# Layer-norm epilogue: the low-half split of x shared between VectorE and GpSimd, with its hand-off to the matmuls

A Trainium2 kernel in raw Bass, reviewed for correctness before it was run.

## The reference

~~~python
import math
import jax
import jax.numpy as jnp
from jax import lax
import numpy as np
D_MODEL = 2048
BATCH = 1
SEQ = 256
DEPTH = 2
CHUNK = 64
N_A_LAYERS = DEPTH // 2
N_B_LAYERS = DEPTH - N_A_LAYERS
MEM_LEN = 256
MEM_HEADS = 4
MEM_WIDTH = D_MODEL // 4
MEM_HEAD_DIM = MEM_WIDTH // MEM_HEADS
MAIN_WIDTH = D_MODEL - MEM_WIDTH
SSM_HEAD_DIM = 64
SSM_HEADS = MAIN_WIDTH // SSM_HEAD_DIM
SSM_GROUPS = 4
SSM_STATE = 128
CONV_WIDTH = 4
SSM_CONV_DIM = MAIN_WIDTH + 2 * SSM_GROUPS * SSM_STATE
IN_A_WIDTH = MAIN_WIDTH + SSM_CONV_DIM + SSM_HEADS + MEM_WIDTH
DT_MIN = 1e-3
DT_MAX = 1e-1
ATTN_HEAD_DIM = 64
ATTN_HEADS = MAIN_WIDTH // ATTN_HEAD_DIM
KV_HEADS = 4
WINDOW = 128
WINDOW_CHUNKS = WINDOW // CHUNK
ROPE_THETA = 10000.0
IN_B_WIDTH = MAIN_WIDTH + MEM_WIDTH
KV_WIDTH = 2 * KV_HEADS * ATTN_HEAD_DIM
PEER_HEADS = 8
PEER_KEYS = 128
PEER_EXPERTS = PEER_KEYS * PEER_KEYS
PEER_QUERY_DIM = 128
PEER_TOPK = 16
PEER_BLOCK = 128
DEEPNORM_ALPHA = (2.0 * DEPTH) ** 0.25
DEEPNORM_BETA = (8.0 * DEPTH) ** -0.25
LN_EPS = 1e-5
RMS_EPS = 1e-5
kernel_name = 'hybrid_ssd_swa_peer_yoco_block'
def layer_norm(x, g, b):
    xf = x.astype(jnp.float32)
    mu = jnp.mean(xf, axis=-1, keepdims=True)
    var = jnp.mean(jnp.square(xf - mu), axis=-1, keepdims=True)
    return ((xf - mu) * lax.rsqrt(var + LN_EPS) * g.astype(jnp.float32) + b.astype(jnp.float32)).astype(x.dtype)
def grouped_rms_norm(y, g):
    b, s, w = y.shape
    yg = y.reshape(b, s, SSM_GROUPS, w // SSM_GROUPS)
    yg = yg * lax.rsqrt(jnp.mean(jnp.square(yg), axis=-1, keepdims=True) + RMS_EPS)
    return yg.reshape(b, s, w) * g.astype(jnp.float32)
def rope_tables(positions, dim):
    inv = 1.0 / (ROPE_THETA ** (jnp.arange(0, dim, 2, dtype=jnp.float32) / dim))
    ang = positions.astype(jnp.float32)[..., None] * inv
    return jnp.cos(ang), jnp.sin(ang)
def apply_rope(t, cos, sin):
    t1, t2 = jnp.split(t, 2, axis=-1)
    c = cos[:, :, None, :].astype(t.dtype)
    s = sin[:, :, None, :].astype(t.dtype)
    return jnp.concatenate([t1 * c - t2 * s, t1 * s + t2 * c], axis=-1)
def causal_depthwise_conv(u, w, bias):
    ch = u.shape[-1]
    out = lax.conv_general_dilated(u, w[:, None, :].astype(u.dtype), window_strides=(1,),
                                   padding=[(CONV_WIDTH - 1, 0)],
                                   dimension_numbers=('NWC', 'WIO', 'NWC'),
                                   feature_group_count=ch)
    return out + bias.astype(u.dtype)
def ssd_chunked(xs, dt, a, bm, cm):
    b, s, h, p = xs.shape
    nc = s // CHUNK
    r = h // SSM_GROUPS
    f32 = jnp.float32
    xdt = (xs.astype(f32) * dt[..., None]).reshape(b, nc, CHUNK, SSM_GROUPS, r, p)
    a_dt = (dt * a).reshape(b, nc, CHUNK, SSM_GROUPS, r)
    a_cs = jnp.cumsum(a_dt, axis=2)
    bc = bm.astype(f32).reshape(b, nc, CHUNK, SSM_GROUPS, SSM_STATE)
    cc = cm.astype(f32).reshape(b, nc, CHUNK, SSM_GROUPS, SSM_STATE)
    seg = a_cs[:, :, :, None] - a_cs[:, :, None, :]
    tri = jnp.tril(jnp.ones((CHUNK, CHUNK), dtype=bool))[None, None, :, :, None, None]
    l_dec = jnp.exp(jnp.where(tri, seg, -jnp.inf))
    cb = jnp.einsum('bclgn,bcsgn->bclsg', cc, bc)
    y_diag = jnp.einsum('bclsg,bclsgr,bcsgrp->bclgrp', cb, l_dec, xdt)
    decay_states = jnp.exp(a_cs[:, :, -1:] - a_cs)
    states = jnp.einsum('bclgn,bclgr,bclgrp->bcgrpn', bc, decay_states, xdt)
    chunk_decay = jnp.exp(a_cs[:, :, -1])
    def step(hst, inp):
        st, dec = inp
        return dec[..., None, None] * hst + st, hst
    init = jnp.zeros((b, SSM_GROUPS, r, p, SSM_STATE), f32)
    _, prev = lax.scan(step, init, (jnp.swapaxes(states, 0, 1), jnp.swapaxes(chunk_decay, 0, 1)))
    prev = jnp.swapaxes(prev, 0, 1)
    y_off = jnp.einsum('bclgn,bcgrpn,bclgr->bclgrp', cc, prev, jnp.exp(a_cs))
    return (y_diag + y_off).reshape(b, s, h, p)
def mamba2_mixer(z, xbc, dt_raw, conv_w, conv_b, dt_bias, a_log, d_skip, norm_g):
    b, s, _ = z.shape
    f32 = jnp.float32
    xbc = jax.nn.silu(causal_depthwise_conv(xbc, conv_w, conv_b))
    xs = xbc[..., :MAIN_WIDTH].reshape(b, s, SSM_HEADS, SSM_HEAD_DIM)
    bm = xbc[..., MAIN_WIDTH:MAIN_WIDTH + SSM_GROUPS * SSM_STATE].reshape(b, s, SSM_GROUPS, SSM_STATE)
    cm = xbc[..., MAIN_WIDTH + SSM_GROUPS * SSM_STATE:].reshape(b, s, SSM_GROUPS, SSM_STATE)
    dt = jax.nn.softplus(dt_raw.astype(f32) + dt_bias.astype(f32))
    a = -jnp.exp(a_log.astype(f32))
    y = ssd_chunked(xs, dt, a, bm, cm)
    y = y + xs.astype(f32) * d_skip.astype(f32)[:, None]
    y = y.reshape(b, s, MAIN_WIDTH) * jax.nn.silu(z.astype(f32))
    return grouped_rms_norm(y, norm_g).astype(z.dtype)
def chunk_band(t):
    b, s, kh, d = t.shape
    nc = s // CHUNK
    tc = t.reshape(b, nc, CHUNK, kh, d)
    tp = jnp.pad(tc, ((0, 0), (WINDOW_CHUNKS - 1, 0), (0, 0), (0, 0), (0, 0)))
    return jnp.concatenate([tp[:, i:i + nc] for i in range(WINDOW_CHUNKS)], axis=2)
def sliding_window_attention(q, k_band, v_band, band_valid, sinks):
    b, s, h, d = q.shape
    nc = s // CHUNK
    grp = h // KV_HEADS
    qc = q.reshape(b, nc, CHUNK, KV_HEADS, grp, d)
    sc = jnp.einsum('bclkgd,bcwkd->bckglw', qc, k_band).astype(jnp.float32) * (d ** -0.5)
    sc = jnp.where(band_valid[None, :, None, None, None, :], sc, -jnp.inf)
    sink = jnp.broadcast_to(sinks.astype(jnp.float32).reshape(1, 1, KV_HEADS, grp, 1, 1),
                            (b, nc, KV_HEADS, grp, CHUNK, 1))
    probs = jax.nn.softmax(jnp.concatenate([sc, sink], axis=-1), axis=-1)[..., :-1]
    out = jnp.einsum('bckglw,bcwkd->bclkgd', probs.astype(v_band.dtype), v_band)
    return out.reshape(b, s, h * d)
def memory_attention(mq, mem, w_mem_kv):
    b, s, _ = mq.shape
    m = mem.shape[1]
    q = mq.reshape(b, s, MEM_HEADS, MEM_HEAD_DIM)
    kv = mem @ w_mem_kv
    k = kv[..., :MEM_WIDTH].reshape(b, m, MEM_HEADS, MEM_HEAD_DIM)
    v = kv[..., MEM_WIDTH:].reshape(b, m, MEM_HEADS, MEM_HEAD_DIM)
    sc = jnp.einsum('bshd,bmhd->bhsm', q, k).astype(jnp.float32) * (MEM_HEAD_DIM ** -0.5)
    probs = jax.nn.softmax(sc, axis=-1)
    return jnp.einsum('bhsm,bmhd->bshd', probs.astype(v.dtype), v).reshape(b, s, MEM_WIDTH)
def peer_ffn(x, wq, subkeys, u, v):
    b, s, dm = x.shape
    q = (x @ wq).reshape(b, s, PEER_HEADS, 2, PEER_QUERY_DIM // 2)
    sc = jnp.einsum('bshtd,htkd->bshtk', q, subkeys).astype(jnp.float32)
    top_s, top_i = lax.top_k(sc, PEER_TOPK)
    cand = top_s[..., 0, :, None] + top_s[..., 1, None, :]
    cand = cand.reshape(b, s, PEER_HEADS, PEER_TOPK * PEER_TOPK)
    best_s, best_c = lax.top_k(cand, PEER_TOPK)
    i1 = jnp.take_along_axis(top_i[..., 0, :], best_c // PEER_TOPK, axis=-1)
    i2 = jnp.take_along_axis(top_i[..., 1, :], best_c % PEER_TOPK, axis=-1)
    idx = i1 * PEER_KEYS + i2
    gate = jax.nn.softmax(best_s, axis=-1).astype(x.dtype)
    n_tok = b * s
    nsel = PEER_HEADS * PEER_TOPK
    xt = x.reshape(n_tok // PEER_BLOCK, PEER_BLOCK, dm)
    it = idx.reshape(n_tok // PEER_BLOCK, PEER_BLOCK, nsel)
    gt = gate.reshape(n_tok // PEER_BLOCK, PEER_BLOCK, nsel)
    def block(args):
        xb, ib, gb = args
        hid = jnp.einsum('td,tkd->tk', xb, u[ib])
        act = jax.nn.gelu(hid, approximate=False) * gb
        return jnp.einsum('tk,tkd->td', act, v[ib])
    out = lax.map(block, (xt, it, gt))
    return out.reshape(b, s, dm)
def setup_inputs(seed: int = 0) -> dict:
    key = jax.random.key(seed)
    ks = jax.random.split(key, 24)
    f32 = jnp.float32
    nrm = lambda k, shp, sc: jax.random.normal(k, shp, f32) * sc
    x = nrm(ks[0], (BATCH, SEQ, D_MODEL), 1.0)
    mem = nrm(ks[1], (BATCH, MEM_LEN, D_MODEL), 1.0)
    positions = jnp.broadcast_to(jnp.arange(SEQ, dtype=jnp.int32)[None, :], (BATCH, SEQ))
    w_in_a = nrm(ks[2], (N_A_LAYERS, D_MODEL, IN_A_WIDTH), D_MODEL ** -0.5)
    conv_w = nrm(ks[3], (N_A_LAYERS, CONV_WIDTH, SSM_CONV_DIM), CONV_WIDTH ** -0.5)
    conv_b = nrm(ks[4], (N_A_LAYERS, SSM_CONV_DIM), 0.01)
    uu = jax.random.uniform(ks[5], (N_A_LAYERS, SSM_HEADS), f32)
    dt0 = jnp.exp(uu * (math.log(DT_MAX) - math.log(DT_MIN)) + math.log(DT_MIN))
    dt_bias = dt0 + jnp.log(-jnp.expm1(-dt0))
    a_log = jnp.log(jax.random.uniform(ks[6], (N_A_LAYERS, SSM_HEADS), f32, minval=1.0, maxval=16.0))
    d_skip = 1.0 + nrm(ks[7], (N_A_LAYERS, SSM_HEADS), 0.1)
    ssm_norm_g = 1.0 + nrm(ks[8], (N_A_LAYERS, MAIN_WIDTH), 0.02)
    w_kv_shared = nrm(ks[9], (D_MODEL, KV_WIDTH), D_MODEL ** -0.5)
    w_in_b = nrm(ks[10], (N_B_LAYERS, D_MODEL, IN_B_WIDTH), D_MODEL ** -0.5)
    attn_sinks = nrm(ks[11], (N_B_LAYERS, ATTN_HEADS), 0.5)
    w_mem_kv = nrm(ks[12], (DEPTH, D_MODEL, 2 * MEM_WIDTH), D_MODEL ** -0.5)
    w_out = nrm(ks[13], (DEPTH, D_MODEL, D_MODEL), DEEPNORM_BETA * D_MODEL ** -0.5)
    ln_g = 1.0 + nrm(ks[14], (DEPTH, 2, D_MODEL), 0.02)
    ln_b = nrm(ks[15], (DEPTH, 2, D_MODEL), 0.02)
    peer_wq = nrm(ks[16], (DEPTH, D_MODEL, PEER_HEADS * PEER_QUERY_DIM), D_MODEL ** -0.5)
    peer_subkeys = nrm(ks[17], (DEPTH, PEER_HEADS, 2, PEER_KEYS, PEER_QUERY_DIM // 2), (PEER_QUERY_DIM // 2) ** -0.5)
    peer_u = nrm(ks[18], (DEPTH, PEER_EXPERTS, D_MODEL), D_MODEL ** -0.5)
    peer_v = nrm(ks[19], (DEPTH, PEER_EXPERTS, D_MODEL), DEEPNORM_BETA)
    return {'x': x, 'mem': mem, 'positions': positions, 'w_in_a': w_in_a, 'conv_w': conv_w,
            'conv_b': conv_b, 'dt_bias': dt_bias, 'a_log': a_log, 'd_skip': d_skip,
            'ssm_norm_g': ssm_norm_g, 'w_kv_shared': w_kv_shared, 'w_in_b': w_in_b,
            'attn_sinks': attn_sinks, 'w_mem_kv': w_mem_kv, 'w_out': w_out, 'ln_g': ln_g,
            'ln_b': ln_b, 'peer_wq': peer_wq, 'peer_subkeys': peer_subkeys, 'peer_u': peer_u,
            'peer_v': peer_v}
def reference(x, mem, positions, w_in_a, conv_w, conv_b, dt_bias, a_log, d_skip, ssm_norm_g,
              w_kv_shared, w_in_b, attn_sinks, w_mem_kv, w_out, ln_g, ln_b, peer_wq,
              peer_subkeys, peer_u, peer_v):
    b, s, _ = x.shape
    nc = s // CHUNK
    cos, sin = rope_tables(positions, ATTN_HEAD_DIM)
    slot_chunk = jnp.arange(WINDOW) // CHUNK - (WINDOW_CHUNKS - 1)
    band_valid = (jnp.arange(nc)[:, None] + slot_chunk[None, :]) >= 0
    k_band = None
    v_band = None
    o_z = MAIN_WIDTH
    o_c = o_z + SSM_CONV_DIM
    o_d = o_c + SSM_HEADS
    for l in range(DEPTH):
        if l < N_A_LAYERS:
            i = l
            proj = x @ w_in_a[i]
            main = mamba2_mixer(proj[..., :o_z], proj[..., o_z:o_c], proj[..., o_c:o_d],
                                conv_w[i], conv_b[i], dt_bias[i], a_log[i], d_skip[i], ssm_norm_g[i])
            mq = proj[..., o_d:]
        else:
            j = l - N_A_LAYERS
            if j == 0:
                kv = x @ w_kv_shared
                k = apply_rope(kv[..., :KV_WIDTH // 2].reshape(b, s, KV_HEADS, ATTN_HEAD_DIM), cos, sin)
                v = kv[..., KV_WIDTH // 2:].reshape(b, s, KV_HEADS, ATTN_HEAD_DIM)
                k_band = chunk_band(k)
                v_band = chunk_band(v)
            proj = x @ w_in_b[j]
            q = apply_rope(proj[..., :MAIN_WIDTH].reshape(b, s, ATTN_HEADS, ATTN_HEAD_DIM), cos, sin)
            main = sliding_window_attention(q, k_band, v_band, band_valid, attn_sinks[j])
            mq = proj[..., MAIN_WIDTH:]
        mem_out = memory_attention(mq, mem, w_mem_kv[l])
        mixed = jnp.concatenate([main, mem_out], axis=-1) @ w_out[l]
        x = layer_norm(DEEPNORM_ALPHA * x + mixed, ln_g[l, 0], ln_b[l, 0])
        ffn = peer_ffn(x, peer_wq[l], peer_subkeys[l], peer_u[l], peer_v[l])
        x = layer_norm(DEEPNORM_ALPHA * x + ffn, ln_g[l, 1], ln_b[l, 1])
    return x
_drawn_inputs = setup_inputs
def setup_inputs(seed=0):
    import zlib
    import numpy as np
    out = dict(_drawn_inputs(seed))
    spreads = {}
    factors = {'attn_sinks': 8.0}
    for name, (base, spread) in spreads.items():
        noise = np.random.default_rng([zlib.crc32(name.encode()), seed]).standard_normal(out[name].shape)
        drawn = base * np.exp(spread * noise) if base else spread * noise
        out[name] = jnp.asarray(drawn.astype(out[name].dtype))
    for name, factor in factors.items():
        out[name] = (out[name] * factor).astype(out[name].dtype)
    return out
~~~

## The kernel before

This version passed the check below.

Parts that the change does not touch are left out, as marked.

~~~python
import itertools
import concourse.bass as bass
from concourse import mybir
F32 = mybir.dt.float32
F32R = mybir.dt.float32r
U32 = mybir.dt.uint32
I32 = mybir.dt.int32
BF16 = mybir.dt.bfloat16
ALU = mybir.AluOpType
ACT = mybir.ActivationFunctionType
AX = mybir.AxisListType
P = 128
TOK = 256
NT = TOK // P
D = 2048
KC = D // P
PC = D // 2
RING = 4
RAW_SLABS = 3
ARENA = 30720
QX = 4
CQ = KC // QX
AHEAD = 3
MEM_HEADS, MEM_D = 4, 128
MAIN = 1536
MC = MAIN // P
GROUPS = 4
GC = MC // GROUPS
SSM_HEADS = 24
CONV_W = 4
XBC_C = 20
ATT_HEADS = 24
KV_HEADS = 4
PEER_H = 8
KEYS = 128
TOPK = 16
UNITS = NT * PEER_H
PITCH = TOK + 4
LPAD = CONV_W - 1
ALPHA = 4.0 ** 0.25
EPS = 1e-5
NEG = -3.0e38
MASKED = -1.0e30
S_MEM, S_INA, S_OUT, S_WQ, S_EXP, S_INB = 16, 36, KC, PEER_H, KEYS, 20
P_MEM = 0
P_INA = P_MEM + 2 * S_MEM
# ... lines 47 to 50 left out
P_INB = P_V0 + 2 * S_EXP
# ... lines 52 to 55 left out
P_END = P_V1 + 2 * S_EXP
T_MEM = 0
T_INA = T_MEM + S_MEM
T_WQ0 = T_INA + S_INA
T_U0 = T_WQ0 + S_WQ
T_INB = T_U0 + S_EXP
T_WQ1 = T_INB + S_INB
T_U1 = T_WQ1 + S_WQ
R_SINK, R_DTB, R_ALOG, R_END = 0, 24, 48, 72
C_CONVW = R_END
C_CONVB = C_CONVW + XBC_C * CONV_W
C_DSKIP = C_CONVB + XBC_C
C_NORMG = C_DSKIP + MC
C_LN = C_NORMG + MC
C_FREQ = C_LN + 4 * 2 * KC
C_COLS = C_FREQ + 1
R_EPS = C_COLS
PAR = R_EPS + 2
K_IDENT, K_IOTA, K_TRI, K_STRICT = 0, 128, 256, 384
K_ROT, K_DUP, K_MASK = 512, 640, 896
K_COLS = K_MASK + 512
NS = 64
ND = TOK - NS
PAIRS = PEER_H * TOPK // 2
SLOTS = 2
BODY = 4
TRIPS_E = S_EXP // BODY
HEAD_TRIPS = 16
REP_TRIP = 5
WIDE = 8
SPREAD0, SPREAD_END = HEAD_TRIPS * BODY // WIDE, S_EXP // WIDE
QUADS = ND // 4
Q_TRIP = QUADS // (SPREAD_END - SPREAD0)
Q_PIECE = (2, 4, 7, 10, 12, 15)
DOT_PIECE = (2, 5, 8, 10, 13, 15)
GATE_SLAB = tuple(p // 2 - 1 for p in Q_PIECE)
HOUT = 2
STORE_LAG = 4
KEPT = HEAD_TRIPS * BODY
assert Q_TRIP == len(Q_PIECE) and QUADS * 4 == ND
WQ_LOWS = 5
UNIT_FILL = ([("L", "", "L", "", "L", "L", "")] * 2 + [("L", "L", "L", "", "L", "L", "")]
             + [("L", "L", "L", "L", "L", "L", "")] * 7 + [("LL", "LL", "LL", "LL", "LDL", "LL", "DL")]
             + [("LDLL", "", "LDLL", "L", "LDLL", "L", "L")] * 4 + [("LDLL", "", "LLL", "L", "LDLL", "L", "L")])
UNIT_TAIL = ("L", "L", "L", "L", "L", "", "")
assert WQ_LOWS + "".join(map("".join, UNIT_FILL)).count("L") == 2 * S_WQ - AHEAD + 2 * (HEAD_TRIPS - 1) * BODY
assert "".join(map("".join, UNIT_FILL)).count("D") + len(DOT_PIECE) * (SPREAD_END - SPREAD0) == PAIRS
ACC_FROM, ACC_TO = 2, 119
NORM_BANKS = 7
XN_PARTS = ((0, 1), (1, 2), (2, 4))
LATE, SEEN = TOK - 64, TOK - 64 + P
LATE_SINK, EARLY_SINK = 0, SEEN + 1
LATE_AT, EARLY_AT = 1, 1 + LATE
SLAB_TRIG, SLAB_VTR, SLAB_SIN, SLAB_ROPE, SLAB_KDUP = 2, 4, 4, 5, 7
SLAB_GROUP = 8
A_MEM, A_Z = XBC_C, XBC_C + MEM_HEADS
A_PLAIN = 12
A_EXP, A_ADT, A_CS, A_CB, A_XST, A_GROUP, A_SILU = 4, 9, 12, 22, 24, 27, 30
ROPES = 2 + MC
ROT_BANK = (2, 3, 7)
Q_MEM, Q_SWA = 4, 8
# ... lines 117 to 140 left out
def build(nc, dram):
    ctxs = []
    def sem(name):
        c = nc.semaphore(name)
# ... lines 145 to 157 left out
    xx = sb("xx", [P, KC, 2, TOK], F32R)
    xh, xl = xx[:, :, 0, :], xx[:, :, 1, :]
    raw = sb("raw", [P, RAW_SLABS, 2 * PC], F32)
    wh = sb("wh", [P, RING, PC], F32R)
# ... lines 162 to 194 left out
    psc = nc.psum_tensor("ps", [P, 8, 512], F32)
# ... lines 196 to 233 left out
    xn = A(0, NT, D)
    xt = A(4096, KC, TOK)
    lnst = A(20200, NT, 4, 6)
    lnmv = A(20300, NT, 8)
    qt = A(8192, PEER_H, TOK)
    subk = A(10240, PEER_H, KEYS)
    sc = A(12288, UNITS, 2, KEYS)
    sw = A(16384, 2, 2, KEYS)
    top_v = A(16896, 2, TOPK)
    top_i = A(16928, 2, TOPK, dt=U32)
    top_f = A(16960, 2, TOPK)
    cand = A(16992, 2, TOPK, TOPK)
    best_v = A(17504, TOPK)
    best_i = A(17520, 3, TOPK, dt=U32)
    best_f = A(17568, 2, TOPK)
    pick = A(17600, 2 * TOPK, TOPK)
    sel = A(18112, 3, UNITS * TOPK)
    gsm = A(18880, 2, UNITS)
    gsm_s = par[:, R_EPS + 1:R_EPS + 2]
    rep = A(18944, P)
    idx_f = A(19072, P)
    h_kept = A(0, KEPT, ND)
    gate_of = A(KEPT * ND, S_EXP - KEPT, ND)
    gbuf = [A(S_EXP * ND + j * D, D) for j in range(SLOTS)]
    xrep = A(S_EXP * ND + SLOTS * D, D)
    vacc, y_tile, low_t = xrep, xrep, gbuf[0]
    gate_s = sel_t[:, 0, 0:PAIRS]
    gate_t = par[:, R_DTB:R_DTB + ND]
    raw_full = [sem(f"raw_full{j}") for j in range(RAW_SLABS)]
    half_in = sem("half_in")
    hi_ready, lo_ready, piece_used = sem("hi_ready"), sem("lo_ready"), sem("piece_used")
    evac_done, cross_out, fold_done = sem("evac_done"), sem("cross_out"), sem("fold_done")
    consts_in, l0_in, subk_in, l1_in = (sem(n) for n in ("consts_in", "l0_in", "subk_in", "l1_in"))
    memx_in = [sem(f"memx_in{q}") for q in range(QX)]
    eps_set, ident_loaded = sem("eps_set"), sem("ident_loaded")
    xh_ready, x_ready = sem("xh_ready"), sem("x_ready")
    vtr_ready, vn_ready, spill_done = sem("vtr_ready"), sem("vn_ready"), sem("spill_done")
    conv_done, silu_done = sem("conv_done"), sem("silu_done")
    dt_ready, dtx_ready, dte_ready, dtl_in, dtl_ready = (
        sem(n) for n in ("dt_ready", "dtx_ready", "dte_ready", "dtl_in", "dtl_ready"))
    adt_ready, cs_ready, cs_evac = sem("adt_ready"), sem("cs_ready"), sem("cs_evac")
    cb_ready, cbm_ready = sem("cb_ready"), sem("cbm_ready")
    cbo_ready = sem("cbo_ready")
    xst_ready, xdt_ready = sem("xst_ready"), sem("xdt_ready")
    row_ready, ex_ready, m_ready = (sem(n) for n in ("row_ready", "ex_ready", "m_ready"))
    dtwh_ready, dtw_ready = sem("dtwh_ready"), sem("dtw_ready")
    dtc_ready, dtc_evac = sem("dtc_ready"), sem("dtc_evac")
    adth_ready, adtr_ready = sem("adth_ready"), sem("adtr_ready")
    y_ready, y_done = sem("y_ready"), sem("y_done")
    ysq_ready, ms_ready, rms_ready, cat_ready = (sem(n) for n in ("ysq_ready", "ms_ready", "rms_ready", "cat_ready"))
    s_ready, negm_ready, p_ready, pn_ready = (sem(n) for n in ("s_ready", "negm_ready", "p_ready", "pn_ready"))
    pt_ready, pt_evac, o_ready, o_evac = (sem(n) for n in ("pt_ready", "pt_evac", "o_ready", "o_evac"))
    acth_ready, actl_ready, act_ready = sem("acth_ready"), sem("actl_ready"), sem("act_ready")
    ident_ready = sem("ident_ready")
    bank_ready = sem("bank_ready")
    var_ready, std_ready, rstd_ready = sem("var_ready"), sem("std_ready"), sem("rstd_ready")
    xn0_ready, xn1_ready = sem("xn0_ready"), sem("xn1_ready")
    xtr_ready, xta_ready = sem("xtr_ready"), sem("xta_ready")
    xtd_ready = sem("xtd_ready")
    sc_ready, sc_evac = sem("sc_ready"), sem("sc_evac")
    gd_ready, ge_ready, sel_ready, selt_ready, selt_evac = (
        sem(n) for n in ("gd_ready", "ge_ready", "sel_ready", "selt_ready", "selt_evac"))
    onehot_ready, hot_ready, g_ready, g_evac, g_mul = (
        sem(n) for n in ("onehot_ready", "hot_ready", "g_ready", "g_evac", "g_mul"))
    h_stored = [sem(f"h_stored{j}") for j in range(HOUT)]
    h_loaded = [sem(f"h_loaded{j}") for j in range(BODY)]
    trig_in, trig_ready, cossin_ready = sem("trig_in"), sem("trig_ready"), sem("cossin_ready")
    rot_ready, rope_done, kdup_ready, kdup_evac = (sem(n) for n in ("rot_ready", "rope_done", "kdup_ready", "kdup_evac"))
    vtr1_ready, vn1_ready = sem("vtr1_ready"), sem("vn1_ready")
    out_done = sem("out_done")
    xr_ready, xr_evac = sem("xr_ready"), sem("xr_evac")
    sidx_ready, rep_ready, idx_ready = sem("sidx_ready"), sem("rep_ready"), sem("idx_ready")
    gath_in = [sem(f"gath_in{j}") for j in range(SLOTS)]
    slot_free, vacc_ready = sem("slot_free"), sem("vacc_ready")
    gs_ready, hid_ready, hidg_ready = sem("gs_ready"), sem("hid_ready"), sem("hidg_ready")
    low_moved, up_moved = sem("low_moved"), sem("up_moved")
    dup_ready, xz_ready = sem("dup_ready"), sem("xz_ready")
    act_own, dve_own, dve_settled = sem("act_own"), sem("dve_own"), sem("dve_settled")
    w_in, u_in, v_in = dram["w"], dram["u"], dram["v"]
    u_rows, v_rows = dram["urows"], dram["v"].rearrange("c p d -> (c p) d")
    h_dram, spill = dram["h"], dram["spill"]
    ATT = [[(0, m) for m in range(2)], [(0, m) for m in range(2)] + [(1, c) for c in range(MC)]]
    ATT0 = [0, 2]
    def both_heads(s):
        return ssb[:, s, :, :].rearrange("p (a b) c -> p a (b c)", a=2)
    def normalised(layer, g):
        return sum(2 if swa else 1 for swa, _ in (ATT[0] + ATT[1])[:ATT0[layer] + g + 1])
    def with_sink(s, u):
        r, late = u // 2, u % 2
        return both_heads(s)[:, r, LATE_SINK:EARLY_AT] if late else both_heads(s)[:, r, EARLY_AT:EARLY_SINK + 1]
    def raw_piece(p):
        return raw[:, p // 2 % RAW_SLABS, p % 2 * PC:(p % 2 + 1) * PC]
    block_cm = nc.Block()
    block = block_cm.__enter__()
    @block.sync
    def _(sp):
        def slab(src, p):
            n = p // 2
            if n >= RAW_SLABS:
                sp.wait_ge(lo_ready, 2 * (n - RAW_SLABS) + 2)
            sp.dma_start(raw[:, n % RAW_SLABS, :], src).then_inc(raw_full[n % RAW_SLABS], 16)
        def stream(row0, p0, n):
            for k in range(n):
                slab(w_in[row0 + k, :, :], p0 + 2 * k)
        def queries(layer, row, p0):
            stream(row, p0, RAW_SLABS)
            sp.wait_ge(x_ready, QX * (3 if layer == 0 else 5))
            sp.dma_start(subk[:, :, :], dram["subk"][layer, :, :, :]).then_inc(subk_in, 16)
            sp.dma_start(rep, dram["rep"]).then_inc(subk_in, 16)
            stream(row + RAW_SLABS, p0 + 2 * RAW_SLABS, S_WQ - RAW_SLABS)
        def load_x(name, q):
            sp.dma_start(in_raw[:, q * CQ:(q + 1) * CQ, :], dram[name][:, q * CQ:(q + 1) * CQ, :])\
                .then_inc(memx_in[q], 16)
        load_x("memT", 0)
        sp.dma_start(raw[:, 0, 0:PC], w_in[0, :, 0:PC]).then_inc(raw_full[0], 16)
# ... lines 349 to 359 left out
        stream(2, 4, S_MEM // 2 - 2)
        for q in range(QX):
            sp.wait_ge(x_ready, q + 1)
            load_x("xT", q)
        stream(S_MEM // 2, S_MEM, S_MEM // 2)
# ... lines 365 to 398 left out
        stream(row_inb, P_INB, 2 * BODY // 2)
        sp.wait_ge(x_ready, QX * 4)
        sp.dma_start(rcon, dram["rcon"]).then_inc(l1_in, 16)
        sp.dma_start(posi, dram["pos"].partition_broadcast(P)).then_inc(l1_in, 16)
# ... lines 403 to 407 left out
        experts(1, P_U1, P_V1)
        for q in range(QX):
            sp.wait_ge(xta_ready, 3 * 8 + 2 * (q + 1))
            sp.wait_ge(xtd_ready, 3 * 8 + 2 * (q + 1))
            sp.dma_start(dram["out"][:, q * CQ:(q + 1) * CQ, :], xt[:, q * CQ:(q + 1) * CQ, :]).then_inc(out_done, 16)
        sp.wait_ge(out_done, 16 * QX)
    @block.scalar
    def _(act):
# ... lines 416 to 458 left out
        def high_quarter(n, q):
            act.wait_ge(memx_in[q], 16 * (n + 1))
            nc.scalar.activation(xh[:, q * CQ:(q + 1) * CQ, :], in_raw[:, q * CQ:(q + 1) * CQ, :],
                                 ACT.Copy).then_inc(xh_ready, 1)
        def exps(layer, k):
            g = ATT0[layer] + k
# ... lines 465 to 492 left out
        def norm(n, p_end, p_next):
            if n < 3:
                hi(p_next, 0)
            for q in range(QX) if n % 2 else ():
                act.wait_ge(bank_ready, NORM_BANKS * n + 2 * q + 1)
                nc.scalar.activation(y_tile[NS:P, q * 512:(q + 1) * 512], ps[0:NS, q, :], ACT.Copy).then_inc(up_moved, 1)
# ... lines 499 to 509 left out
            if n < 3:
                hi(p_next + 2, 2)
            for q in range(QX):
                b = 2 * q
                act.wait_ge(xtr_ready, 8 * n + b + 1)
                for c in (2 * b, 2 * b + 1):
                    gain, shift = C_LN + 2 * n * KC + c, C_LN + (2 * n + 1) * KC + c
                    nc.scalar.activation(xt[:, c, :], ps[:, b, (c % 2) * TOK:(c % 2 + 1) * TOK], ACT.Identity,
                                         bias=par[:, shift:shift + 1], scale=par[:, gain:gain + 1])\
                        .then_inc(xta_ready, 1)
                if n < 3:
                    act.wait_ge(xta_ready, 8 * n + 2 * (q + 1))
                    act.wait_ge(xtd_ready, 8 * n + 2 * (q + 1))
                    nc.scalar.activation(xh[:, q * CQ:(q + 1) * CQ, :], xt[:, q * CQ:(q + 1) * CQ, :],
                                         ACT.Copy).then_inc(xh_ready, 1)
        def scores_out(layer, h):
            act.wait_ge(sc_ready, PEER_H * layer + h + 1)
# ... lines 527 to 756 left out
    def _(pe):
# ... lines 758 to 763 left out
        def slab_t(piece, slab, par_, s4, first=False, x_from=None, then=None, lone=False, t0=0, side_t0=None):
# ... lines 765 to 769 left out
            for e in range(2):
                j = (2 * s4 + e) % RING
                pe.wait_ge(lo_ready, piece + (e + 1))
                for k in range(KC // 2):
                    kc = e * (KC // 2) + k
                    if x_from is not None and kc % CQ == 0:
                        pe.wait_ge(x_ready, x_from + kc // CQ + 1)
                    w_hi, w_lo = (w[:, j, k * P:(k + 1) * P] for w in (wh, wl))
                    mm(both, w_hi, xx[:, kc, :, t0:], kc == 0, False, skip_group_check=True)
                    last = mm(side, w_lo, xh[:, kc, t0:], False, kc == KC - 1, skip_group_check=True)
                last.then_inc(piece_used, 1)
                if e == 0 and not lone:
# ... lines 782 to 784 left out
        def t_stage(p0, t0, n, x_count, closed=True, second=None):
            lead = t0 == 0
            for s in range(2):
                if lead and s == 1:
                    pe.wait_ge(ident_ready, 1)
                slab_t(p0 + 2 * s, t0 + s, s, s, first=lead, x_from=QX * (x_count - 1) if s == 0 else None,
                       lone=s == 0, then=second if s else None)
            with pe.Fori(1, n // 2) as i:
# ... lines 793 to 840 left out
        def inject(bank):
            t = bank // 4
            for k in range(4):
                out = ps[:, bank, k * P:(k + 1) * P]
                x_h, x_l = (x[:, bank % 4 * 4 + k, t * P:(t + 1) * P] for x in (xh, xl))
                mm(out, x_h, ident_r, k == 0, False, skip_group_check=True)
                mm(out, x_l, ident_r, False, False, skip_group_check=True)
# ... lines 848 to 912 left out
        def to_dims(n):
            for b in range(8):
                for k, (first, _) in enumerate(XN_PARTS):
                    if b == first:
                        pe.wait_ge(xn0_ready, len(XN_PARTS) * n + k + 1)
# ... lines 918 to 930 left out
        def swa_scores(c, bank):
            kv = 2 * c // (ATT_HEADS // KV_HEADS)
            (q0, k0), (q1, k1) = ((proj1[rows, Q_SWA + c, :], kdup[rows, kv, :]) for rows in (slice(0, 64), slice(64, P)))
            mm(ps[:, bank, 0:LATE], q0[:, P:TOK], k0[:, TOK - LATE:TOK], True, True)
            mm(ps[:, bank + 1, 0:LATE], q1[:, P:TOK], k1[:, TOK - LATE:TOK], True, True)
# ... lines 936 to 954 left out
        def outs(layer, k, bank, free):
# ... lines 956 to 960 left out
            if swa:
                kv = 2 * c // (ATT_HEADS // KV_HEADS)
                of = slice(kv * 64, kv * 64 + 64)
                p0, p1 = pt[:, g % 2, 0, :], pt[:, g % 2, 1, :]
                o0, o1 = ps[0:64, bank, 0:TOK], ps[64:P, bank, 0:TOK]
# ... lines 966 to 978 left out
        def scores(layer, h, t0):
# ... lines 980 to 984 left out
            for t in range(NT):
                for half in range(2):
                    rows = slice(64 * half, 64 * half + 64)
                    last = mm(ps[:, 2 + 2 * (h % 3) + half, t * P:(t + 1) * P],
                              qt[rows, h, t * P:(t + 1) * P], subk[rows, h, :], True, True)
            last.then_inc(sc_ready, 1)
        def queries(layer, p0, t0, x_count):
            for k in range(S_WQ):
                def then(e, k=k):
                    if e and k:
                        scores(layer, k - 1, t0)
                slab_t(p0 + 2 * k, t0 + k, k % 2, k, x_from=QX * (x_count - 1) if k == 0 else None, then=then,
                       lone=k == 0)
        def experts(layer, u0, v0, t0):
# ... lines 999 to 1024 left out
            for b in range(4):
                for c in range(4):
                    for r in range(2):
                        last = mm(ps[r * NS:(r + 1) * NS, 2 + b, c * P:(c + 1) * P], xt[:, 4 * b + c, 0:NS], ident,
                                  True, True)
                last.then_inc(xr_ready, 1)
# ... lines 1031 to 1063 left out
        for c in range(KC):
            if c % CQ == 0:
                pe.wait_ge(x_ready, QX + c // CQ + 1)
            w = dtw_f[:, c * 2 * SSM_HEADS:c * 2 * SSM_HEADS + P]
            mm(ps[:, 6, 0:TOK], w, xh[:, c, :], c == 0, False)
            last = mm(ps[:, 6, 0:TOK], w, xl[:, c, :], False, c == KC - 1)
            if c == CQ - 1:
                fold(T_MEM + S_MEM - 1, 1)
        last.then_inc(dtc_ready, 1)
# ... lines 1073 to 1208 left out
                mem_scores(1, g, bank)
            else:
                pe.wait_ge(rope_done, g + 1)
                swa_scores(g - 2, bank)
        for k in range(S_INB):
            g = k - SLAB_GROUP
            def then(e, k=k, g=g):
                if e == 0 and g == 1:
                    pe.wait_ge(kdup_evac, KV_HEADS // 2)
                    pe.wait_ge(vn1_ready, 2)
                if e == 0 and g >= 1:
                    turns(1, g - 1)
                if e == 0 and g >= 0:
                    group_scores(g, 2)
                if e == 1:
                    if g >= 1:
                        outs(1, g - 1, 6, n0 + g - 1)
                    beside_inb(k)
            slab_t(P_INB + 2 * k, T_INB + k, k % 2, k, x_from=3 * QX if k == 0 else None, then=then, lone=k == 0)
        g = S_INB - SLAB_GROUP
        fold(T_INB + S_INB - 1, 1)
        turns(1, g - 1)
        group_scores(g, 2)
        outs(1, g - 1, 6, n0 + g - 1)
        beside_inb(S_INB)
        pe.wait_ge(evac_done, T_INB + S_INB)
        pe.wait_ge(rope_done, g + 2)
        swa_scores(g - 1, 0)
        pe.wait_ge(negm_ready, n0 + g + 1)
        inject(2)
        inject(3)
        turns(1, g)
        outs(1, g, 6, n0 + g)
        pe.wait_ge(negm_ready, n0 + g + 2)
        inject(0)
        inject(1)
        turns(1, g + 1)
        outs(1, g + 1, 7, n0 + g)
        inject(4)
        inject(5)
        pe.wait_ge(o_evac, n0 + g + 1)
        inject(6)
        pe.wait_ge(o_evac, 16)
        inject(7)
        n_stage(2, P_OUT1, S_OUT + S_EXP, S_OUT, injected=True)
        to_dims(2)
        queries(1, P_WQ1, T_WQ1, 5)
        experts(1, P_U1, P_V1, T_U1)
        to_dims(3)
    @block.gpsimd
    def _(pool):
        def gather(rows_of, n, j):
            if n >= SLOTS:
                pool.wait_ge(slot_free, n - (SLOTS - 1))
            pool.indirect_dma_start(out=gbuf[n % SLOTS], out_offset=None, in_=rows_of,
                                    in_offset=bass.IndirectOffsetOnAxis(ap=idx[:, j:j + 1], axis=0))\
                .then_inc(gath_in[n % SLOTS], 16)
        for layer in range(2):
            base = 2 * PAIRS * layer
            pool.wait_ge(evac_done, (T_U0, T_U1)[layer])
            nc.gpsimd.memset(xx[:, :, :, 0:NS].bitcast(F32), 0.0).then_inc(xz_ready, 1)
            pool.wait_ge(xz_ready, layer + 1)
            pool.wait_ge(idx_ready, layer + 1)
            for j in range(PAIRS):
                gather(u_rows, base + j, j)
            for j in range(PAIRS):
                gather(v_rows, base + PAIRS + j, j)
                if j == SLOTS - 1:
                    pool.wait_ge(slot_free, base + PAIRS)
                    nc.gpsimd.memset(vacc[NS:P, :], 0.0).then_inc(vacc_ready, 1)
                    pool.wait_ge(vacc_ready, layer + 1)
    @block.vector
    def _(dve):
        own = Chain(dve, dve_own, dve_settled)
        v = nc.vector
        def lo(p, j):
            dve.wait_ge(hi_ready, p + 1)
            v.tensor_tensor(wl[:, j, :], raw_piece(p), wh[:, j, :].bitcast(F32), ALU.subtract).then_inc(lo_ready, 1)
        def ahead(p0):
            for n in range(AHEAD):
                lo(p0 + n, n)
        def split_t(p0, n, done=0):
            for p in range(p0 + done, p0 + 2 * n):
                lo(p, p % RING)
        def low_x(src, n):
            for q in range(QX):
                low_quarter(src, n, q)
        def low_quarter(src, n, q):
            part = slice(q * CQ, (q + 1) * CQ)
            dve.wait_ge(xh_ready, QX * n + q + 1)
            v.tensor_tensor(xl[:, part, :], src[:, part, :], xh[:, part, :].bitcast(F32), ALU.subtract)\
                .then_inc(x_ready, 1)
        def act_low(src, chunk, low_of, high_of):
            dve.wait_ge(acth_ready, chunk + 1)
            v.tensor_tensor(low_of, src, high_of.bitcast(F32), ALU.subtract).then_inc(actl_ready, 1)
        def split_n(p0, c0, n, source):
            for i in range(n // 2):
                for s in range(2):
                    for e in range(2):
                        lo(i * RING + (p0 + 2 * s + e), 2 * s + e)
                    act_low(source(i, s), i * 2 + (c0 + s), act_l[:, s, :], act_h[:, s, :])
        def top(layer, k, bank):
            swa, c = ATT[layer][k]
            g = ATT0[layer] + k
            s = g % 3
            if k >= 3:
                dve.wait_ge(pt_ready, g - 2)
            if swa:
                sink = par[:, R_SINK + 2 * c:R_SINK + 2 * c + 2].unsqueeze(2).broadcast_to([P, 2, 2])
                own.mark(v.tensor_copy(both_heads(s)[:, :, LATE_SINK:EARLY_SINK + 1:EARLY_SINK], sink))
            dve.wait_ge(s_ready, g + 1)
            flat = both_heads(s)
            mx, negm = (asm[:, s, n, :] for n in (0, 1))
            if swa:
                mask = rcon[:, 3 * P:].unsqueeze(1).broadcast_to([P, 2, SEEN])
                own.link(v.scalar_tensor_tensor(out=flat[:, :, LATE_AT:EARLY_SINK], in0=ps[:, bank:bank + 2, 0:SEEN],
                                                scalar=64 ** -0.5, in1=mask, op0=ALU.mult, op1=ALU.add))
# ... lines 1326 to 1338 left out
            own.link(v.reciprocal(den, den))
            if ATT[layer][k][0]:
                of, flat = den.rearrange("p (a b) -> p a b", a=2), both_heads(s)
                late, early = flat[:, :, LATE_AT:EARLY_AT], flat[:, :, EARLY_AT:EARLY_SINK]
                v.tensor_tensor(late, late, of[:, :, 1:2].broadcast_to([P, 2, LATE]), ALU.mult).then_inc(pn_ready, 1)
                v.tensor_tensor(early, early, of[:, :, 0:1].broadcast_to([P, 2, P]), ALU.mult).then_inc(pn_ready, 1)
                return
            v.tensor_tensor(ssb[:, s, :, :], ssb[:, s, :, :], den.unsqueeze(2).broadcast_to([P, 4, TOK]),
                            ALU.mult).then_inc(pn_ready, 1)
        def att_own(layer, g):
            n = 1
            for l, groups in enumerate(ATT):
                n += 2 * SSM_HEADS * l
                for k, (swa, _) in enumerate(groups):
                    n += 3
                    if (l, k) == (layer, g):
                        return n
        def norm(n, p_end, p_next):
            if n < 3:
                lo(p_next, 0)
            def summed(k):
                if k == NORM_BANKS:
                    dve.wait_ge(piece_used, p_end)
                else:
                    dve.wait_ge(bank_ready, NORM_BANKS * n + k + 1)
            for half in range(2):
                for k in range(4) if n % 2 == 0 else ():
                    t, q = k // 2, 2 * half + k % 2
                    summed(4 * half + k)
                    own.mark(v.bn_stats(out=lnst[:, t, q, :], in_=ps[:, 4 * t + q, :]))
                for q in (2 * half, 2 * half + 1) if n % 2 else ():
                    upper = y_tile[NS:P, q * 512:(q + 1) * 512]
                    dve.wait_ge(up_moved, 2 * (n - 1) + q + 1)
                    own.link(v.tensor_tensor(upper, upper, ps[NS:P, q, :], ALU.add))
                    own.mark(v.bn_stats(out=lnst[:, 0, q, :], in_=y_tile[:, q * 512:(q + 1) * 512]))
                    summed(2 * q + 1)
                    own.mark(v.bn_stats(out=lnst[:, 1, q, :], in_=ps[:, 4 + q, :]))
            own.sync()
            for t in range(NT):
                own.mark(v.bn_aggr(out=lnmv[:, t, 0:2], in_=lnst[:, t, :, :].rearrange("p a b -> p (a b)")))
            own.sync()
            v.tensor_scalar(lnmv[:, :, 5:6], lnmv[:, :, 0:1], -1.0, None, ALU.mult).then_inc(var_ready, 1)
            dve.wait_ge(std_ready, n + 1)
            own.link(v.reciprocal(lnmv[:, :, 3:4], lnmv[:, :, 2:3]))
            own.link(v.tensor_scalar(lnmv[:, :, 3:4], lnmv[:, :, 3:4], ALPHA, None, ALU.mult))
            dve.wait_ge(var_ready, n + 1)
            v.tensor_tensor(lnmv[:, :, 4:5], lnmv[:, :, 5:6], lnmv[:, :, 3:4], ALU.mult).then_inc(rstd_ready, 1)
            for b, e in XN_PARTS:
                v.tensor_scalar(xn[:, 1, b * 512:e * 512], ps[:, 4 + b:4 + e, :].rearrange("p a b -> p (a b)"),
                                lnmv[:, 1, 0:1], lnmv[:, 1, 3:4], ALU.subtract, ALU.mult).then_inc(xn1_ready, 1)
            for q in range(QX):
                b = 2 * q + 1
                dve.wait_ge(xtr_ready, 8 * n + b + 1)
                for c in (2 * b, 2 * b + 1):
                    gain, shift = C_LN + 2 * n * KC + c, C_LN + (2 * n + 1) * KC + c
                    v.tensor_scalar(xt[:, c, :], ps[:, b, (c % 2) * TOK:(c % 2 + 1) * TOK], par[:, gain:gain + 1],
                                    par[:, shift:shift + 1], ALU.mult, ALU.add).then_inc(xtd_ready, 1)
                if n < 3 and q >= 1:
                    low_quarter(xt, n + 2, q - 1)
                if n < 3 and q == 2:
                    lo(p_next + 1, 1)
            if n < 3:
                low_quarter(xt, n + 2, QX - 1)
                lo(p_next + 2, 2)
        def experts(layer, w0, v0, c0):
            at_piece, at_dot = itertools.count(AHEAD), itertools.count()
            def low(n):
                for _ in range(n):
                    k = next(at_piece)
                    lo(w0 + k, k % RING)
            low(WQ_LOWS)
            s0, s1 = sw[:, 0], sw[:, 1]
            sums, left = (cand[:, k].rearrange("p a b -> p (a b)") for k in range(2))
            pairs = pick.rearrange("p (w k) a -> p w k a", w=2)
            def gathered(n):
                dve.wait_ge(gath_in[n % SLOTS], 16 * (n // SLOTS + 1))
                return gbuf[n % SLOTS]
            def dot():
                j = next(at_dot)
                if j == 0:
                    dve.wait_ge(xr_evac, 4 * (layer + 1))
                rows_u = gathered(2 * PAIRS * layer + j)
                v.scalar_tensor_tensor(out=rows_u, in0=rows_u, scalar=1.0, in1=xrep, op0=ALU.mult, op1=ALU.mult,
                                       accum_out=hid[:, j:j + 1]).then_inc(slot_free, 1)
            def unit(i):
                head, tail = i < UNITS, i > 0
                fills = UNIT_FILL[i] if head else UNIT_TAIL
                done = slice((i - 1) * TOPK, i * TOPK)
                def fill(gap):
                    for work in fills[gap]:
                        if work == "L":
                            low(1)
                        else:
                            dot()
                    own.sync()
                if head:
                    if i < PEER_H:
                        dve.wait_ge(sc_evac, PEER_H * layer + i + 1)
                    own.mark(v.tensor_copy(s0, sc[:, i, :, :]))
                if tail:
                    own.mark(v.max_index(best_i[:, 0, 8:16], best_v[:, 8:16], left))
                fill(0)
                if tail:
                    own.mark(v.tensor_scalar(best_i[:, 1, :], best_i[:, 0, :], 4, None, ALU.logical_shift_right))
                    own.mark(v.tensor_scalar(best_i[:, 2, :], best_i[:, 0, :], TOPK - 1, None, ALU.bitwise_and))
                if head:
                    for t in range(2):
                        own.mark(v.max(top_v[:, t, 0:8], s0[:, t, :]))
                fill(1)
                if tail:
                    own.mark(v.tensor_copy(best_f, best_i[:, 1:3, :]))
                    own.mark(v.tensor_scalar(sel[:, 2, done], best_v, best_v[:, 0:1], None, ALU.subtract))
                if head:
                    for t in range(2):
                        own.mark(v.max_index(top_i[:, t, 0:8], top_v[:, t, 0:8], s0[:, t, :]))
                        own.mark(v.match_replace(out=s1[:, t, :], in_to_replace=top_v[:, t, 0:8],
                                                 in_values=s0[:, t, :], imm_value=NEG))
                fill(2)
                if tail:
                    own.mark(v.tensor_tensor(pick, best_f.rearrange("p w k -> p (w k)").unsqueeze(2)
# ... lines 1459 to 1513 left out
            def gate_kept(q):
                dve.wait_ge(g_evac, q + (layer * QUADS + 1))
                if q == 0:
                    dve.wait_ge(evac_done, (T_U0, T_U1)[layer] + KEPT)
                part = h_kept[:, :, 4 * q:4 * q + 4]
                v.tensor_tensor(part, part, ps[:, 2 + q % 4, :].rearrange("p (t i) -> p i t", t=4)[:, 0:KEPT, :],
                                ALU.mult).then_inc(g_mul, 1)
            def spread(q):
                if q >= 2:
                    dve.wait_ge(g_ready, q + (layer * QUADS - 1))
                quad = slice(4 * q, 4 * q + 4)
                v.tensor_tensor(hot[:, q % 2], iota.unsqueeze(1).unsqueeze(1).broadcast_to([P, 2, 4, P]),
                                sel_t[:, :, quad].unsqueeze(3).broadcast_to([P, 2, 4, P]),
# ... lines 1527 to 1582 left out
        v.memset(epsc, EPS).then_inc(eps_set, 1)
        low_quarter(in_raw, 0, 0)
        lo(P_MEM, 0)
        low_quarter(in_raw, 0, 1)
        dve.wait_ge(ident_loaded, 16)
        v.tensor_copy(ident_r, ident_in).then_inc(ident_ready, 1)
        low_quarter(in_raw, 0, 2)
        lo(P_MEM + 1, 1)
        low_quarter(in_raw, 0, 3)
        lo(P_MEM + 2, 2)
        lo(P_MEM + 3, 3)
        split_t(P_MEM, S_MEM, done=RING)
        dve.wait_ge(dtwh_ready, 3)
        v.tensor_tensor(dtw_r[:, 0:KC, 1, :], dtw[:, :, :], dtw_r[:, 0:KC, 0, :].bitcast(F32), ALU.subtract).then_inc(dtw_ready, 1)
        low_x(in_raw, 1)
        own.mark(v.memset(lcon[:, 2, :], 1.0 / (GC * P)))
# ... lines 1599 to 1641 left out
        for p in range(RING, 2 * S_INA):
# ... lines 1643 to 1668 left out
            if k == A_ADT + 2:
                dve.wait_ge(adth_ready, 1)
                v.tensor_tensor(adt_r[:, 1, :], dts[:, 6, :], adt_r[:, 0, :].bitcast(F32), ALU.subtract).then_inc(adtr_ready, 1)
            if k == A_CS + 1:
                dve.wait_ge(cs_ready, 1)
# ... lines 1674 to 1729 left out
        angle = ang[:, 3, :].unsqueeze(1).broadcast_to([P, 2, TOK])
        def trig(part):
            if part == 0:
                dve.wait_ge(l1_in, 64)
                own.link(v.tensor_copy(ang[:, 2, :], posi))
                own.link(v.tensor_scalar(ang[:, 3, :], ang[:, 2, :], par[:, C_FREQ:C_FREQ + 1], None, ALU.mult))
                own.mark(v.tensor_scalar(ang[:, 4, :], ang[:, 3, :], 0.15915494309189535, 0.25, ALU.mult, ALU.add))
                own.link(v.tensor_scalar(ang[:, 5, :], ang[:, 3, :], 0.15915494309189535, 0.0, ALU.mult, ALU.add))
            if part == 1:
                own.link(v.tensor_scalar(wide, turns, 12582912.0, None, ALU.add))
                own.link(v.tensor_scalar(turns, wide, -12582912.0, None, ALU.add))
                own.link(v.scalar_tensor_tensor(out=wide, in0=turns, scalar=-6.28125, in1=angle,
                                                op0=ALU.mult, op1=ALU.add))
            if part == 2:
                own.link(v.scalar_tensor_tensor(out=wide, in0=turns, scalar=-0.0019350051879882812, in1=wide,
                                                op0=ALU.mult, op1=ALU.add))
# ... lines 1746 to 1819 left out
def kernel(x, mem, positions, w_in_a, conv_w, conv_b, dt_bias, a_log, d_skip, ssm_norm_g, w_kv_shared, w_in_b,
# ... lines 1821 to 1865 left out
    for k, a in arrays.items():
        dram[k[3:]] = nc.dram_tensor(k, a.shape, mybir.dt.from_np(a.dtype), kind="ExternalInput").ap()
    dram["out"] = nc.dram_tensor("out_x", (P, KC, TOK), F32, kind="ExternalOutput").ap()
    dram["h"] = nc.dram_tensor("h_scratch", (S_EXP, P, ND), F32, kind="Internal").ap()
    dram["spill"] = nc.dram_tensor("kv_scratch", (P, 2048), F32, kind="Internal").ap()
# ... lines 1871 to 1875 left out
~~~

## The change

After each of the first three layer norms, x is split into a rounded high half and a low residual for the two-term float32r matmuls. VectorE made all four residual quarters while also writing half of `xt`. The change gives quarters 1 and 3 to the otherwise idle GpSimd engine, which signals them on a new semaphore `pool_low`. VectorE waits for each signal and then raises `x_ready` itself, so consumers still see four increments per norm in quarter order.

~~~diff
--- before.py
+++ after.py
@@ -287,8 +287,9 @@
     ident_ready = sem("ident_ready")
     bank_ready = sem("bank_ready")
     var_ready, std_ready, rstd_ready = sem("var_ready"), sem("std_ready"), sem("rstd_ready")
     xn0_ready, xn1_ready = sem("xn0_ready"), sem("xn1_ready")
+    pool_low = sem("pool_low")
     xtr_ready, xta_ready = sem("xtr_ready"), sem("xta_ready")
     xtd_ready = sem("xtd_ready")
     sc_ready, sc_evac = sem("sc_ready"), sem("sc_evac")
     gd_ready, ge_ready, sel_ready, selt_ready, selt_evac = (
@@ -1262,10 +1263,20 @@
                 pool.wait_ge(slot_free, n - (SLOTS - 1))
             pool.indirect_dma_start(out=gbuf[n % SLOTS], out_offset=None, in_=rows_of,
                                     in_offset=bass.IndirectOffsetOnAxis(ap=idx[:, j:j + 1], axis=0))\
                 .then_inc(gath_in[n % SLOTS], 16)
+        def low_halves(n):
+            for k, q in enumerate((1, 3)):
+                part = slice(q * CQ, (q + 1) * CQ)
+                pool.wait_ge(xh_ready, QX * (n + 2) + q + 1)
+                nc.gpsimd.tensor_tensor(xl[:, part, :], xt[:, part, :], xh[:, part, :].bitcast(F32), ALU.subtract)\
+                    .then_inc(pool_low, 1)
+        low_halves(0)
         for layer in range(2):
             base = 2 * PAIRS * layer
+            if layer:
+                low_halves(1)
+                low_halves(2)
             pool.wait_ge(evac_done, (T_U0, T_U1)[layer])
             nc.gpsimd.memset(xx[:, :, :, 0:NS].bitcast(F32), 0.0).then_inc(xz_ready, 1)
             pool.wait_ge(xz_ready, layer + 1)
             pool.wait_ge(idx_ready, layer + 1)
@@ -1392,14 +1403,18 @@
                 for c in (2 * b, 2 * b + 1):
                     gain, shift = C_LN + 2 * n * KC + c, C_LN + (2 * n + 1) * KC + c
                     v.tensor_scalar(xt[:, c, :], ps[:, b, (c % 2) * TOK:(c % 2 + 1) * TOK], par[:, gain:gain + 1],
                                     par[:, shift:shift + 1], ALU.mult, ALU.add).then_inc(xtd_ready, 1)
-                if n < 3 and q >= 1:
-                    low_quarter(xt, n + 2, q - 1)
+                if n < 3 and q == 1:
+                    low_quarter(xt, n + 2, 0)
                 if n < 3 and q == 2:
                     lo(p_next + 1, 1)
             if n < 3:
-                low_quarter(xt, n + 2, QX - 1)
+                dve.wait_ge(pool_low, 2 * n + 1)
+                dve.sem_inc(x_ready, 1)
+                low_quarter(xt, n + 2, 2)
+                dve.wait_ge(pool_low, 2 * n + 2)
+                dve.sem_inc(x_ready, 1)
                 lo(p_next + 2, 2)
         def experts(layer, w0, v0, c0):
             at_piece, at_dot = itertools.count(AHEAD), itertools.count()
             def low(n):
~~~

## The check

The check is the build for the chip, then a run in the instruction-level simulator with its race detector on. The run must end, and the outputs must be finite and agree with the reference within bounds. The ways it can end:

A. it passes
B. a data race: two accesses to the same memory (SBUF, PSUM or DRAM) that nothing orders, a PSUM bank conflict among them
C. a semaphore race: a wait that different increments can meet, or an increment or clear that is not ordered with a wait and can change what the wait sees
D. deadlock or hang: instructions wait on each other for ever, whether the build finds the cycle, the simulator stops, or the run times out
E. NaN or inf turns up in an output or on the way
F. wrong values: finite, but they differ from the reference by more than the check allows
G. a read of memory that was never written or still holds another tile's data, or an access out of bounds
H. the build refuses the kernel: no space, an operand or instruction that the hardware rules do not allow, or a check of the builder such as low-precision accumulation
I. the chip stops the program with an error

## The review, before the run

**Hand-off on `x_ready` (least trust).** Per norm there are now four increments on two different paths. Quarters 0 and 2 increment when a VectorE instruction completes, through `low_quarter(...)` and its `.then_inc(x_ready, 1)`. Quarters 1 and 3 increment through the bare `dve.sem_inc(x_ready, 1)`. The PSUM page of the Trainium skill says that semaphore operations run on the sequencer, which waits only for earlier work to be dispatched, not completed.

Take n = 0, where `x_ready` starts at 8.
- PE waits for 9, 10, 11 and 12 through `pe.wait_ge(x_ready, x_from + kc // CQ + 1)`.
- Value 9 should mean that quarter 0 landed. No wait on VectorE between `low_quarter(xt, n + 2, 0)` and the first `sem_inc` covers that subtraction. `pool_low >= 1` needs only `xh_ready >= 10`, which needs `xtd_ready >= 4`, and those writes precede the subtraction.
- Value 11 should mean that quarter 2 landed. `low_quarter(xt, n + 2, 2)` is followed by `dve.wait_ge(pool_low, 2 * n + 2)`, which depends on GpSimd quarter 3 and `xh_ready >= 12`, not on quarter 2's low half. The second `sem_inc` can formally supply the eleventh count.

Likely timing hides this. A GpSimd subtraction over 1024 elements per partition takes about 2.2 µs against about 1.2 µs on VectorE, and GpSimd runs quarter 3 after quarter 1. Values would therefore probably be right in a run. An ordering check that separates sequencer increments from engine completions would still find waits that either increment can meet. The kernel's own style (`own.sync()`, `pool.wait_ge(xz_ready, layer + 1)` straight after the memset) shows that program order on one engine is not taken as completion. No self-wait guards these `sem_inc` calls.

**Counts.** `low_halves` adds two to `pool_low` per norm. VectorE waits for 1,2 then 3,4 then 5,6. `x_ready` still gains four per norm, so the totals `QX * 3`, `QX * 4` and `QX * 5` hold on the sync engine and PE. Safe.

**GpSimd inputs.** `pool.wait_ge(xh_ready, QX * (n + 2) + q + 1)` matches `low_quarter`'s count. ACT writes that `xh` quarter only after `xta_ready` and `xtd_ready` reach `8 * n + 2 * (q + 1)`, so both writers of the `xt` quarter precede it. Safe.

**Write over old `xl`.** PE's earlier reads of `xl` precede its `xtr_ready` increments. ACT waits for those before `xh_ready`, and GpSimd follows. Safe.

**Memset of `xx[:, :, :, 0:NS]`.** It follows `evac_done >= T_U0` or `T_U1`. That comes after the query matmuls, whose `x_ready` waits cover GpSimd's subtractions. Safe.

**Arena reuse.** `h_kept` spans 0 to 12288 and covers `xt` at 4096 to 8192, but its writers follow the query stage. The sync engine's loads wait for the full `x_ready` total, which includes both GpSimd quarters. Gathers use 24576 and up. Safe.

**Deadlock.** The GpSimd order is norm 0, experts 0, norms 1 and 2, experts 1, which is the kernel's own order. VectorE finishes all eight `xt` writes before its first `pool_low` wait. GpSimd has issued layer 0's gathers before norm 1 needs it. No cycle was found.

**Legality.** No operand is in PSUM. Shapes are [128, 4, 256], one source is bitcast to F32, and the output is F32R, as VectorE used. The existing GpSimd memset bitcasts F32R to F32, so a restriction on F32R output is possible, though nothing shown states one.

**Numerics.** It is the same subtraction into the same dtype, and the result should match. Nothing is read unwritten.

Chances: A 37%, B 7%, C 44%, D 2%, E 1%, F 2%, G 1%, H 5%, I 1%.
Forecast: C.

## The result

The version failed with a semaphore race.

~~~text
SemaphoreRace: DVE (I-21869) increments semaphore 121:x_ready from 9 to 10 and is not ordered after PE (I-10955)'s wait for it >= 9, which can be met by DVE (I-21859) (incremented it to 9) and also by this update: on hardware the wait may pass after either.
~~~

## The repair

A later version passed the same check. Against the failing version:

~~~diff
--- before.py
+++ after.py
@@ -1404,22 +1404,22 @@
                     gain, shift = C_LN + 2 * n * KC + c, C_LN + (2 * n + 1) * KC + c
                     v.tensor_scalar(xt[:, c, :], ps[:, b, (c % 2) * TOK:(c % 2 + 1) * TOK], par[:, gain:gain + 1],
                                     par[:, shift:shift + 1], ALU.mult, ALU.add).then_inc(xtd_ready, 1)
                 if n < 3 and q == 1:
                     low_quarter(xt, n + 2, 0)
                 if n < 3 and q == 2:
                     lo(p_next + 1, 1)
             if n < 3:
                 dve.wait_ge(pool_low, 2 * n + 1)
-                dve.sem_inc(x_ready, 1)
+                v.tensor_copy(lnmv[:, 0, 7:8], iota[:, 0:1]).then_inc(x_ready, 1)
                 low_quarter(xt, n + 2, 2)
                 dve.wait_ge(pool_low, 2 * n + 2)
-                dve.sem_inc(x_ready, 1)
+                v.tensor_copy(lnmv[:, 1, 7:8], iota[:, 0:1]).then_inc(x_ready, 1)
                 lo(p_next + 2, 2)
         def experts(layer, w0, v0, c0):
             at_piece, at_dot = itertools.count(AHEAD), itertools.count()
             def low(n):
                 for _ in range(n):
                     k = next(at_piece)
                     lo(w0 + k, k % RING)
             low(WQ_LOWS)
             s0, s1 = sw[:, 0], sw[:, 1]
~~~

## Why

**The fault.** Before the change, all four quarters raised `x_ready` through `low_quarter(...)`. Each increment was attached to a VectorE subtraction by `.then_inc(x_ready, 1)`. The change replaced the increments for quarters 1 and 3 with `dve.sem_inc(x_ready, 1)`. That is a bare semaphore operation with no engine work behind it, so it is not held back by VectorE instructions that are issued but unfinished.

**The count.** The low halves of the two loaded inputs (`memT`, then `xT`) give `x_ready` eight increments before the first norm. At n = 0, `low_quarter(xt, n + 2, 0)` should make it 9 and the first `sem_inc` should make it 10. PE waits with `pe.wait_ge(x_ready, x_from + kc // CQ + 1)`. With eight counts already used, its wait for quarter 0 is `>= 9`.

The instruction numbers fit this reading. After quarter 0's subtraction, the code issues:
- for q = 2, one wait, two `tensor_scalar`, and the wait and subtraction of `lo(p_next + 1, 1)`;
- for q = 3, one wait and two `tensor_scalar`;
- the `pool_low` wait and the `sem_inc`.

That is ten instructions, the distance from I-21859 to I-21869, if each wait takes one number.

**Why nothing orders the two increments.** The `sem_inc` follows `dve.wait_ge(pool_low, 2 * n + 1)`. GpSimd's quarter 1 needs `xh_ready >= 10`, which needs `xtd_ready >= 4`. The fourth `xtd_ready` increment comes from a `tensor_scalar` issued before quarter 0's subtraction, so no link in that chain waits for the subtraction. The simulated run did see the subtraction make 9 and the `sem_inc` make 10. The checker objects that the wait for 9 can be met by either one. If the `sem_inc` came first, PE could pass while quarter 0 of `xl` did not yet hold its new values.

The second `sem_inc` has the same shape. It follows `low_quarter(xt, n + 2, 2)`, and its `pool_low` wait does not depend on that subtraction, so the wait for 11 is exposed in the same way. The message names only the first pair, and no run shows the second being reported.

**The repair.** Each `dve.sem_inc(x_ready, 1)` becomes a one-column `v.tensor_copy(...).then_inc(x_ready, 1)`. The copy queues on VectorE behind the subtraction, and its increment fires when the copy completes. The four increments of a norm are again completions of VectorE instructions in issue order, as they were in the version before the change, which passed. The preceding `pool_low` wait still holds the copy back until GpSimd's quarter has landed. Value 9 now means quarter 0, 10 adds quarter 1, and so on.

This is a cure, because the order now exists in the engine. The data copied is irrelevant: `iota[:, 0:1]` is a constant, and no line shown reads column 7 of `lnmv`. The rest of the change is untouched by the repair and took part in the passing run: `pool_low`, `low_halves`, its place in the GpSimd program and its waits.

**Not settled.** A self-wait before each `sem_inc`, such as `dve.wait_ge(x_ready, QX * (n + 2) + 1)` before the first, should also supply the missing order. It was not run.

## On a chip

It could do harm: the Trainium skill's PSUM page says a sequencer-only increment can fire while earlier engine work is still in flight, so PE could read an old quarter 0 of `xl` and compute wrong values with no error. The time needed for GpSimd's own subtraction probably keeps VectorE's subtraction ahead in most runs; that is an inference from the code and measured rates, and no chip run is shown.

## The review in hindsight

The review chose the right letter and the right pair of increments. The deciding step was to ask what each value of `x_ready` must mean, and then to follow `pool_low >= 1` back through `xh_ready >= 10` to `xtd_ready >= 4`. That showed that "those writes precede the subtraction", so nothing covered it. The message names exactly that wait, `>= 9`.

One weakness is the weight of 37% left on a pass. Its remark "Likely timing hides this" was about values, and it went on to say that an ordering check would still find the waits; timing does not bear on whether a wait can be met by two unordered increments. In the reported run the increments did land in the intended order, and the check still failed. The same item had already found the missing order, so the chance for C could have been well above that for A.

The items marked safe (counts, GpSimd inputs, write over old `xl`, memset of `xx[:, :, :, 0:NS]`, arena reuse) and the finding of no deadlock stand as far as the check shows, since the repaired version keeps that code and passes. The doubt about an F32R output on GpSimd was not borne out.

## What to carry to other kernels

When a counting semaphore mixes increments attached to engine instructions with bare `sem_inc` calls, do not take program order on that engine as the order of the counts. For every value a consumer waits for, name the event it stands for and check that later increments cannot arrive before it. One remedy to consider is to attach the relayed increment to a compute instruction (not a DMA) on the same engine, placed after the wait for the other engine, and to check the order of the counts again; here a one-column copy on VectorE passed the check.
